# A change to a kernel

A Trainium2 kernel in Tile. Each change is traced through the code before it is run; then its result is given, and at the end why.

## The inputs

From the reference program:

~~~python
D_MODEL = 1024
BATCH = 1
SEQ = 1024
DEPTH = 4
CTX_LEN = 256
GRID_W = 64
N_MIXERS = 3
WIDTH = D_MODEL
POOL_WINDOWS = (2, 4, 8, 16)
N_POOL_GROUPS = 4
POOL_GROUP = WIDTH // N_POOL_GROUPS
HEAD_DIM = 64
N_HEADS = WIDTH // HEAD_DIM
WIN_ROWS_MAX = 8
WIN_COLS = 16
CONV_WIDTH = 3
EPS = 1e-6
N_POOL_LAYERS = (DEPTH + 2) // 3
N_NA_LAYERS = (DEPTH + 1) // 3
N_CONV_LAYERS = DEPTH // 3
kernel_name = "hybrid_pool_natten_shortconv_dit"
_drawn_inputs = setup_inputs
def setup_inputs(seed: int = 0) -> dict:
    key = jax.random.key(seed)
    ks = jax.random.split(key, 20)
    nrm = jax.random.normal
    d, w = D_MODEL, WIDTH
    return {
        "x": nrm(ks[0], (BATCH, SEQ, d), jnp.float32),
        "c": nrm(ks[1], (BATCH, d), jnp.float32),
        "ctx": nrm(ks[2], (BATCH, CTX_LEN, d), jnp.float32),
        "c_ctx": nrm(ks[3], (d,), jnp.float32),
        "norm_g": 1.0 + 0.02 * nrm(ks[4], (DEPTH, d), jnp.float32),
        "ada_w": 0.5 * d ** -0.5 * nrm(ks[5], (DEPTH, d, 3 * d), jnp.float32),
        "ada_b": 0.01 * nrm(ks[6], (DEPTH, 3 * d), jnp.float32),
        "pool_w_in": d ** -0.5 * nrm(ks[7], (N_POOL_LAYERS, d, 2 * w), jnp.float32),
        "pool_w_grp": POOL_GROUP ** -0.5 * nrm(ks[8], (N_POOL_LAYERS, N_POOL_GROUPS, POOL_GROUP, POOL_GROUP), jnp.float32),
        "pool_scale": 1.0 + 0.1 * nrm(ks[9], (N_POOL_LAYERS, w), jnp.float32),
        "pool_w_out": w ** -0.5 * nrm(ks[10], (N_POOL_LAYERS, w, d), jnp.float32),
        "na_w_in": d ** -0.5 * nrm(ks[11], (N_NA_LAYERS, d, 4 * w), jnp.float32),
        "na_rpb": 0.1 * nrm(ks[12], (N_NA_LAYERS, N_HEADS, 2 * WIN_ROWS_MAX - 1, 2 * WIN_COLS - 1), jnp.float32),
        "na_w_out": w ** -0.5 * nrm(ks[13], (N_NA_LAYERS, w, d), jnp.float32),
        "conv_w_in": d ** -0.5 * nrm(ks[14], (N_CONV_LAYERS, d, 4 * w), jnp.float32),
        "conv_dw": CONV_WIDTH ** -0.5 * nrm(ks[15], (N_CONV_LAYERS, CONV_WIDTH, w), jnp.float32),
        "conv_db": 0.01 * nrm(ks[16], (N_CONV_LAYERS, w), jnp.float32),
        "conv_w_out": w ** -0.5 * nrm(ks[17], (N_CONV_LAYERS, w, d), jnp.float32),
        "final_g": 1.0 + 0.02 * nrm(ks[18], (d,), jnp.float32),
    }
def setup_inputs(seed=0):
    import zlib
    import numpy as np
    out = dict(_drawn_inputs(seed))
    spreads = {}
    factors = {'ctx': 2.981,
     'norm_g': 4.291,
     'ada_b': 3.778,
     'na_rpb': 8.0,
     'conv_db': 64.0,
     'final_g': 8.147}
    for name, (base, spread) in spreads.items():
        noise = np.random.default_rng([zlib.crc32(name.encode()), seed]).standard_normal(out[name].shape)
        drawn = base * np.exp(spread * noise) if base else spread * noise
        out[name] = __import__('jax').numpy.asarray(drawn.astype(out[name].dtype))
    for name, factor in factors.items():
        out[name] = (out[name] * factor).astype(out[name].dtype)
    return out
~~~

## The kernel

This version passes the check below. Parts that the changes do not touch are left out, as marked.

~~~python
# ... lines 1 to 3 stand in the diff
import concourse.tile as tile
from concourse import mybir
from concourse.bass_utils import run_bass_kernel_spmd
F32 = mybir.dt.float32
F32R = mybir.dt.float32r
BF16 = mybir.dt.bfloat16
I32 = mybir.dt.int32
AF = mybir.ActivationFunctionType
ALU = mybir.AluOpType
E = mybir.EngineType
P = 128
D = 1024
KT = D // P
SEQ = 1024
CTX = 256
HALF = 512
ROWS = 16
GW = 64
HEADS = 16
HD = 64
CB = 8
NB = GW // CB
# ... lines 26 to 28 left out
MROWS = ROWS + 3 * CB
V_NG, V_AB, V_PS, V_CW, V_CB, V_FG = 0, 32, 128, 144, 168, 176
V_ALL = 184
class Net:
# ... lines 33 to 35 left out
    def nm(self, s):
        self.n += 1
        return f"{s}_{self.n}"
    def slot(self, shape, dt=F32):
        return self.pa.tile(shape, dt, tag="a", name=self.nm("a"))
    def small(self, shape, dt=F32, tag="sm", bufs=4):
        return self.pc.tile(shape, dt, tag=tag, name=self.nm(tag), bufs=bufs)
    def bank(self, shape=(P, HALF)):
        return self.pp.tile(list(shape), F32, tag="mm", name=self.nm("mm"), bufs=self.banks)
# ... lines 45 to 60 stand in the diff
        t = self.nc.tensor
        ks = list(ks)
        for k in ks:
            wh, wl = w(k)
            hh, hl = h(k)
            t.matmul(ps, wh, hh, start=(begin and k == ks[0]), stop=False)
            t.matmul(ps, wh, hl, start=False, stop=False)
            t.matmul(ps, wl, hh, start=False, stop=(end and k == ks[-1]))
    def wk(self, W):
        return lambda k: (W[0][:, k * P:(k + 1) * P], W[1][:, k * P:(k + 1) * P])
    def gemm(self, W, h, ch, ks=range(KT)):
        if ch not in h:
            self.flush()
        ps = self.bank()[:, :(CTX if ch == "c" else HALF)]
        self.mm3(ps, self.wk(W), lambda k: h[ch][k], ks)
        self.tick()
        return ps
    def later(self, delay, fn):
        self.hooks.append([delay, fn])
# ... lines 80 to 87 left out
    def ada_tile(self, l, conds, j, raw=None):
        nc = self.nc
        if raw is None:
            raw = self.pw.tile([P, 1024], F32, tag="raw", name=self.nm("raw"), bufs=2)
        nc.sync.dma_start(raw[:], self.i["ada"][l, j])
        for c in conds:
            junk = self.small([P, 1024], BF16, tag="junk", bufs=1)
            b = V_AB + 24 * l + j
            nc.vector.tensor_tensor_reduce(
                out=junk[:], in0=raw[:], in1=self.sil[c][:], scale=1.0, scalar=self.vec[:, b:b + 1],
                op0=ALU.mult, op1=ALU.add, accum_out=self.AB[l, c][1][:, j:j + 1])
    def gain(self, l, c, k0=0, k1=KT):
        A, m = self.AB[l, c]
        g = V_NG + 8 * l
        self.nc.vector.scalar_tensor_tensor(A[:, k0:k1], m[:, KT + k0:KT + k1], 1.0, self.vec[:, g + k0:g + k1],
                                            op0=ALU.add, op1=ALU.mult)
    def ada_all(self, l, x_parts, c_parts=()):
        for part in (1, 0, 2):
            conds = [c for c, ps in (("x", x_parts), ("c", c_parts)) if part in ps]
            if not conds:
                continue
            for k in range(KT):
                self.ada_tile(l, conds, part * KT + k)
                yield
            if part == 1:
                for c in conds:
                    self.gain(l, c)
        yield
    def background(self, n=None):
        for _ in range(self.bg_rate if n is None else n):
            while self.bg:
                try:
                    next(self.bg[0])
                    break
                except StopIteration:
                    self.bg.pop(0)
    def finish_background(self):
        while self.bg:
            self.background(1)
    def gate(self, l, c="x"):
        return self.AB[l, c][1][:, 2 * KT:3 * KT]
# ... lines 129 to 140 left out
    def rstd_tokens(self, st):
        acc, _, n = st
        nc = self.nc
        q = n // P
        ps = self.bank()
        for j in range(q):
            for s in range(2):
                nc.tensor.matmul(ps[:, j:j + 1], acc[:, s, j * P:(j + 1) * P], self.ones[:, 0:1], start=s == 0, stop=s == 1)
        v = self.small([P, 4], tag="nv", bufs=2)
        nc.vector.tensor_scalar(v[:, :q], ps[:, :q], 1.0 / D, EPS, op0=ALU.mult, op1=ALU.add)
        t = self.small([P, 4], I32, tag="nt", bufs=2)
        nc.vector.tensor_scalar(t[:, :q], v[:, :q].bitcast(I32), 1, None, op0=ALU.logical_shift_right)
        y = self.small([P, 4], tag="ny", bufs=4)
        nc.vector.tensor_scalar(y[:, :q].bitcast(I32), t[:, :q], -1.0, float(0x5F3759DF), op0=ALU.mult, op1=ALU.add)
        for _ in range(3):
            u = self.small([P, 4], tag="nu", bufs=2)
            nc.vector.tensor_tensor(u[:, :q], y[:, :q], y[:, :q], op=ALU.mult)
            nc.vector.scalar_tensor_tensor(u[:, :q], u[:, :q], -0.5, v[:, :q], op0=ALU.mult, op1=ALU.mult)
            y2 = self.small([P, 4], tag="ny", bufs=4)
            nc.vector.scalar_tensor_tensor(y2[:, :q], u[:, :q], 1.5, y[:, :q], op0=ALU.add, op1=ALU.mult)
            y = y2
        dg = self.slot([P, 4, P])
        for j in range(q):
            nc.vector.tensor_scalar(dg[:, j, :], self.ident[:], y[:, j:j + 1], None, op0=ALU.mult)
        return dg, n
    def rstd_spread(self, dg, n):
        bc = self.bank()
        for j in range(n // P):
            self.nc.tensor.matmul(bc[:, j * P:(j + 1) * P], self.ones[:], dg[:, j, :], start=True, stop=True)
        return bc[:, :n]
    def norm_later(self, xs, st, l, c, n, h, key, delays=(1, 1)):
        got = []
        self.later(delays[0], lambda: got.append(self.rstd_tokens(st)))
# ... lines 174 to 180 stand in the diff
        xh = self.pt.tile([P, HALF], F32, tag="t2", name=self.nm("xh"), bufs=3)[:, :n]
# ... lines 182 to 188 stand in the diff
            self.modulate_k(xs[k], rs, l, c, k, dst[k][0], dst[k][1], n)
        return dst
    def hparts(self, n=HALF):
        r = []
        if n == HALF:
            for k in range(KT):
                t = self.slot([P, 2, HALF], F32R)
                r.append((t[:, 0, :], t[:, 1, :]))
        else:
            for k in range(0, KT, 2):
                t = self.slot([P, 4, n], F32R)
                r += [(t[:, 0, :], t[:, 1, :]), (t[:, 2, :], t[:, 3, :])]
        return r
    def xtiles(self, n=HALF):
        r = []
        s = 1024 // n
        for k in range(0, KT, s):
            t = self.slot([P, s, n])
            r += [t[:, j, :] for j in range(s)]
        return r
    def stats(self, xs, n):
        st = self.sumsq_start(n)
# ... lines 211 to 228 stand in the diff
                self.sumsq_add(st, xn[k], k)
            yield ch, xn, st
    def old_from(self, src):
        def f(ch, k):
            t = self.pt.tile([P, HALF], F32, tag="t2", name=self.nm("xo"), bufs=3)
            if ch == "c":
                self.nc.sync.dma_start(t[:, :CTX], self.i["ctxT"][k])
                return t[:, :CTX]
            self.nc.sync.dma_start(t[:], src[k, :, ch * HALF:(ch + 1) * HALF])
            return t[:]
        return f
    POOL_ORDER = (6, 7, 4, 5, 2, 3, 0, 1)
    def pool_in(self, li, h, chunks, first=None):
        nc = self.nc
        win = self.i["pool_in"][li]
# ... lines 244 to 265 stand in the diff
                nc.gpsimd.memset(Uc[k][:, 16 + CTX:], 0.0)
            ps = first.get((t, ch)) if first is not None else None
            if ps is None:
                ps = self.gemm(W[t], h, ch)
            if kind == "g":
                nc.scalar.activation(y[k][ch], ps, AF.Silu)
            elif ch == "c":
                nc.scalar.activation(Uc[k][:, 16:16 + CTX], ps, AF.Copy)
            else:
                nc.scalar.activation(U[k][:, 16 + ch * HALF:16 + (ch + 1) * HALF], ps, AF.Copy)
        def weight(t, own=False):
            if t not in W:
                W[t] = self.weight(win[t[1] + (KT if t[0] == "g" else 0)], own=own)
        def mix(gi, ch, Wg):
            w = 2 << gi
            ks = (2 * gi, 2 * gi + 1)
            n = CTX if ch == "c" else HALF
            t0 = 0 if ch == "c" else ch * HALF
            if ch == "c":
                dt = self.slot([P, 4, CTX], F32R)
                dp = [(dt[:, 0, :], dt[:, 1, :]), (dt[:, 2, :], dt[:, 3, :])]
            else:
                dp = []
                for j in range(2):
                    dt = self.slot([P, 2, HALF], F32R)
                    dp.append((dt[:, 0, :], dt[:, 1, :]))
            for j, k in enumerate(ks):
# ... lines 293 to 296 left out
                while step < w:
                    length -= step
                    s = self.pt.tile([P, HALF + 16], F32, tag="S", name=self.nm("S"), bufs=2)
                    nc.gpsimd.tensor_tensor(s[:, :length], prev[:, off:off + length],
                                            prev[:, off + step:off + step + length], op=ALU.add)
                    prev, off = s, 0
                    step *= 2
                e, m = 16 * gi, w // 2 - 1
                if ch in (0, "c"):
                    nc.vector.tensor_tensor(prev[:, 0:m + 1], prev[:, 0:m + 1], self.edge[:, e:e + m + 1], op=ALU.mult)
                if ch in (1, "c") and m:
                    nc.vector.tensor_tensor(prev[:, n - m:n], prev[:, n - m:n], self.edge[:, e + 8:e + 8 + m], op=ALU.mult)
                d = self.pt.tile([P, HALF], F32, tag="t2", name=self.nm("d"), bufs=3)[:, :n]
                nc.vector.scalar_tensor_tensor(d, prev[:, :n], 1.0 / w, u[:, 16 + t0:16 + t0 + n],
                                               op0=ALU.mult, op1=ALU.subtract)
                self.split(dp[j][0], dp[j][1], d)
            def products():
                for j, k in enumerate(ks):
                    ps = self.bank()[:, :n]
                    self.mm3(ps, lambda kk: tuple(x[:, (2 * j + kk) * P:(2 * j + kk + 1) * P] for x in Wg),
                             lambda kk: dp[kk], range(2))
                    nc.vector.scalar_tensor_tensor(y[k][ch], ps, self.vec[:, V_PS + 8 * li + k:V_PS + 8 * li + k + 1],
# ... lines 319 to 358 stand in the diff
    def run(self):
        tc, nc = self.tc, self.nc
        self.bg, self.bg_rate, self.hooks = [], 2, []
        with tc.tile_pool(name="pc", bufs=1) as self.pc, \
# ... lines 363 to 374 stand in the diff
                self.bg = [self.ada_all(2, (0, 1, 2))]
                with tc.tile_pool(name="pt2", bufs=1) as self.pt, \
                        tc.tile_pool(name="pp2", bufs=1, space=bass.MemoryType.PSUM) as self.pp:
# ... lines 378 to 383 stand in the diff
                    self.rest(y)
    def consts(self):
        nc, i = self.nc, self.i
        self.vec = self.pc.tile([P, V_ALL], F32, name="vec")
        nc.sync.dma_start(self.vec[:], i["vecs"])
        self.ident = self.pc.tile([P, P], F32, name="ident")
        nc.sync.dma_start(self.ident[:], i["ident"])
        self.ones = self.pc.tile([P, P], F32, name="ones")
        nc.vector.memset(self.ones[:], 1.0)
        self.edge = self.pc.tile([P, 64], F32, name="edge")
        nc.sync.dma_start(self.edge[:], i["edge"])
# ... lines 395 to 402 stand in the diff
            self.AB[l, c] = (self.pc.tile([P, KT], F32, name=f"A{l}{c}"), self.pc.tile([P, 3 * KT], F32, name=f"M{l}{c}"))
    def scratch(self):
        d = self.dr
        self.x1 = d.tile([KT, P, SEQ], F32, name="x1")
        self.x2 = d.tile([KT, P, SEQ], F32, name="x2")
        self.x3 = d.tile([KT, P, SEQ], F32, name="x3")
        self.dq = [d.tile([2, HD, SEQ], F32R, name=f"dq{h}") for h in range(HEADS)]
        self.dk = [d.tile([2, HD, SEQ], F32R, name=f"dk{h}") for h in range(HEADS)]
        self.dkc = [d.tile([2, HD, CTX], F32R, name=f"dkc{h}") for h in range(HEADS)]
        self.dv = [d.tile([NB + 2, P, P], F32R, name=f"dv{h}") for h in range(HEADS)]
        self.dg = [d.tile([P, SEQ], F32, name=f"dgate{h}") for h in range(HEADS // 2)]
        self.dy = [d.tile([P, SEQ], F32, name=f"dy{h}") for h in range(HEADS // 2)]
        self.dmask = d.tile([2, MROWS, SEQ], F32R, name="dmask")
    def load_x(self, src, n, off=0):
        xs = self.xtiles(n)
# ... lines 418 to 462 stand in the diff
            nc.sync.dma_start(a[:MROWS, :], i["mask"][r])
            nc.scalar.activation(b[:MROWS, :], a[:MROWS, :], AF.Copy)
            nc.sync.dma_start(self.dmask[r].bitcast(F32), b[:MROWS, :].bitcast(F32))
        self.bg = [self.ada_all(0, (2,), (2,)), self.ada_all(1, (0, 1, 2), (0, 1))]
        self.bg_rate = 3
        y = self.pool_in(0, h, (0, 1, "c"), first)
        self.finish_background()
        self.bg_rate = 2
        yp = {"c": self.hparts(CTX), 0: self.hparts(), 1: self.hparts()}
        for k in self.POOL_ORDER:
            self.split(yp["c"][k][0], yp["c"][k][1], y[k]["c"])
        for p in range(2):
            for k in self.POOL_ORDER:
                for hf in range(2):
                    src = y[k][hf].rearrange("p (r b c) -> p b r c", r=8, b=NB)[:, 4 * p:4 * p + 4]
                    dst = [t.rearrange("p (b r c) -> p b r c", b=4, r=ROWS)[:, :, 8 * hf:8 * hf + 8, :] for t in yp[p][k]]
                    self.split(dst[0], dst[1], src)
        hn = {}
        for ch, xn, st in self.out_proj(i["pool_out"][0], yp, 0, ("c", 0, 1), self.old_from(i["xP"]), self.x1, self.POOL_ORDER):
            c = "c" if ch == "c" else "x"
            self.norm_later(xn, st, 1, c, CTX if ch == "c" else HALF, hn, ch)
        return hn
    def store_kq(self, part, hp, ch, ps):
        nc = self.nc
        n = CTX if ch == "c" else HALF
        t = self.slot([P, 2, HALF], F32R)
        if part == "k":
            nc.scalar.activation(t[:, 0, :n], ps, AF.Copy)
            nc.vector.tensor_tensor(t[:, 1, :n], ps, t[:, 0, :n].bitcast(F32), op=ALU.subtract)
        else:
            nc.scalar.activation(t[:, 0, :n], ps, AF.Copy, scale=HD ** -0.5)
            nc.vector.scalar_tensor_tensor(t[:, 1, :n], ps, HD ** -0.5, t[:, 0, :n].bitcast(F32),
                                           op0=ALU.mult, op1=ALU.subtract)
        for a in range(2):
            if ch == "c":
                d = self.dkc[2 * hp + a][:]
            else:
                d = (self.dk if part == "k" else self.dq)[2 * hp + a][:, :, ch * HALF:(ch + 1) * HALF]
            nc.sync.dma_start(d.rearrange("s d t -> d s t").bitcast(F32), t[a * HD:(a + 1) * HD, :, :n].bitcast(F32))
    def kq_steps(self, pairs, h):
        src = {"k": KT, "q": 0}
        tiles = [(p, hp) for hp in pairs for p in "kq"]
        W = {tiles[0]: self.weight(self.i["na_in"][src[tiles[0][0]] + tiles[0][1]])}
        for t, nxt in zip(tiles, tiles[1:] + [None]):
            part, hp = t
            for ch in ((0, 1, "c") if part == "k" else (0, 1)):
                if ch == 1 and nxt:
                    W[nxt] = self.weight(self.i["na_in"][src[nxt[0]] + nxt[1]])
                n = CTX if ch == "c" else HALF
                ps = self.bank()[:, :n]
                for k in range(KT):
                    self.mm3(ps, self.wk(W[t]), lambda q: h[ch][q], (k,), begin=k == 0, end=k == KT - 1)
                    if k == KT - 1:
                        self.store_kq(part, hp, ch, ps)
                    yield
    def na_first(self, h):
        nc, i = self.nc, self.i
        def v_block(Wv, q, c):
# ... lines 521 to 526 left out
            ps = self.bank()[:, :256]
# ... lines 528 to 530 left out
            nc.scalar.activation(t[:, :, 0, :], pv, AF.Copy)
            nc.vector.tensor_tensor(t[:, :, 1, :], pv, t[:, :, 0, :].bitcast(F32), op=ALU.subtract)
# ... lines 533 to 536 left out
        for q, cs in ((0, (8, 9, 0, 1, 2, 3)), (1, (8, 9, 0, 1, 2, 3)), (0, (4, 5, 6, 7)), (1, (4, 5, 6, 7)),
                      (2, (8, 9, 0, 1, 2, 3, 4, 5, 6, 7)), (3, (8, 9, 0, 1, 2, 3, 4, 5, 6, 7))):
            if q not in Wv:
                Wv[q] = [self.weight(i["na_v"][q, s], own=q == 1) for s in range(2)]
            for n, c in enumerate(cs):
                v_block(Wv[q], q, c)
                if n % 2:
                    self.tick()
        for hp in range(KT):
            if hp == KT - 1:
                for _ in self.kq_steps((0,), h):
                    pass
            W = self.weight(i["na_in"][3 * KT + hp])
            t = self.slot([P, SEQ])
# ... lines 551 to 556 stand in the diff
        lo = self.pt.tile([P, 6, 256], F32R, name="ptlo")
        for t in (hi, lo):
            nc.gpsimd.memset(t[:, 0, P:2 * P].bitcast(F32), 0.0)
            nc.gpsimd.memset(t[:, 5, 0:P].bitcast(F32), 0.0)
        KK = HD + MROWS
        heads, qs, pairs, tiles = {}, {}, {}, {}
        ys = {}
        ld = lambda d, s: nc.sync.dma_start(d.bitcast(F32), s.bitcast(F32))
        def load(h):
            KA, KB = (self.slot([P, SEQ], F32R) for _ in range(2))
            KC = self.slot([P, 1024], F32R)
            V = self.slot([P, NB, P], F32R)
            bias = self.pt.tile([P, 384], F32, tag="bias", name=self.nm("bias"), bufs=2)
            ld(KA[0:HD], self.dk[h][0])
            ld(KA[HD:P], self.dk[h][0])
            ld(KC[0:HD, 0:CTX], self.dkc[h][0])
            ld(KC[HD:P, 0:CTX], self.dkc[h][0])
            ld(KB[0:HD], self.dk[h][1])
            ld(KB[HD:HD + MROWS], self.dmask[1])
            ld(KC[0:HD, CTX:2 * CTX], self.dkc[h][1])
# ... lines 577 to 613 left out
        def maximum(n):
# ... lines 615 to 626 left out
            nm = self.small([P, 1], tag="nmx", bufs=6)
            nc.vector.tensor_scalar(nm[:], mx[:, 0:1], mx[:, 1:2], -1.0, op0=ALU.max, op1=ALU.mult)
            tiles[n] = (lg, nm)
        def exponent(n):
            lg, nm = tiles[n]
# ... lines 632 to 636 left out
        def normalise(n):
# ... lines 638 to 640 left out
            rs = self.small([P, 1], tag="rsum", bufs=6)
            nc.vector.reciprocal(rs[:], sm[:])
            nc.gpsimd.tensor_scalar(pr[:, :L], pr[:, :L], rs[:], 1.0, op0=ALU.mult, op1=ALU.mult)
        def transpose(n):
            h, b = divmod(n, NB)
            mp, qi = divmod(b, 2)
            pr, _ = tiles[n]
# ... lines 648 to 650 left out
            order = [x for x in loc if x[0] <= 2 * mp + 1] + cx + [x for x in loc if x[0] > 2 * mp + 1]
            s0 = order[0][0] - (2 * mp - 1)
            nch = len(order)
            T = self.pp.tile([P, 1024], F32, tag="T", name=self.nm("T"), bufs=1)
# ... lines 655 to 664 left out
        def values(m):
            h, mp = divmod(m, 4)
            hp, a = divmod(h, 2)
            KC, V = heads[h][2:4]
            if a == 0 and mp == 0:
                pairs[hp] = self.slot([P, SEQ])
            O = pairs[hp]
            ops = self.pp.tile([P, 256], F32, tag="O", name=self.nm("O"), bufs=1)
            seq = [3, 4] + [s for s in (0, 1, 2, 5) if 0 <= (2 * mp - 1 + s if s < 5 else 2 * mp + 2) < NB]
            for n, s in enumerate(seq):
# ... lines 675 to 677 left out
                    v = V[:, 2 * mp - 1 + s if s < 5 else 2 * mp + 2, :]
                nc.tensor.matmul(ops[:], v, hi[:, s, :], start=(n == 0), stop=False)
                nc.tensor.matmul(ops[:], v, lo[:, s, :], start=False, stop=(n == len(seq) - 1))
            tt = self.small([P, 256], tag="junk", bufs=1)
            own, oth = slice(a * HD, (a + 1) * HD), slice((1 - a) * HD, (2 - a) * HD)
            nc.scalar.activation(tt[own, :], ops[oth, :], AF.Copy)
            nc.vector.tensor_tensor(O[own, mp * 256:(mp + 1) * 256], ops[own, :], tt[own, :], op=ALU.add)
            if mp == 3 and a == 1:
# ... lines 686 to 692 stand in the diff
        N = HEADS * NB
# ... lines 694 to 701 stand in the diff
            while due >= 1:
                due -= 1
                next(dense, None)
        for n in range(-3, N + 4):
            at(normalise, n + 1)
            at(maximum, n + 2)
            fill(1.25)
            if n % 2 == 0:
                at(lambda x: values(x // 2), n - 2)
            at(transpose, n)
            at(exponent, n + 2)
# ... lines 713 to 740 stand in the diff
        self.finish_background()
        h = {}
        for ch, xn, st in self.out_proj(i["conv_out"], y, 2, (0, 1), self.old_from(self.x2), self.x3):
            self.norm_later(xn, st, 3, "x", HALF, h, ch)
        y32 = self.pool_in(1, h, (0, 1))
        yp = {0: self.hparts(), 1: self.hparts()}
        for ch in (0, 1):
            for k in self.POOL_ORDER:
                self.split(yp[ch][k][0], yp[ch][k][1], y32[k][ch])
        def finish(xn, ch, rs):
            for k in range(KT):
                o = self.pt.tile([P, HALF], F32, tag="t2", name=self.nm("xh"), bufs=3)
                nc.vector.scalar_tensor_tensor(o[:], xn[k], self.vec[:, V_FG + k:V_FG + k + 1], rs, op0=ALU.mult, op1=ALU.mult)
                nc.sync.dma_start(self.out[k, :, ch * HALF:(ch + 1) * HALF], o[:])
        for ch, xn, st in self.out_proj(i["pool_out"][1], yp, 3, (0, 1), self.old_from(self.x3), None, self.POOL_ORDER):
            got = []
            self.later(1, lambda st=st, got=got: got.append(self.rstd_tokens(st)))
            self.later(1, lambda xn=xn, ch=ch, got=got: finish(xn, ch, self.rstd_spread(*got[0])))
        self.flush()
    def conv_in(self, h):
        nc, i = self.nc, self.i
        yp = {0: [], 1: []}
        for k in range(KT):
            z = self.pt.tile([P, SEQ + 2], F32, tag="U", name=self.nm("z"), bufs=3)
            nc.gpsimd.memset(z[:, 0:1], 0.0)
            nc.gpsimd.memset(z[:, SEQ + 1:SEQ + 2], 0.0)
            W = {q: self.weight(i["conv_in"][q * KT + k], own=k == 0) for q in ((1, 2, 3, 0) if k == 0 else (1, 2, 3))}
            cg, sg = self.slot([P, SEQ]), self.slot([P, SEQ])
            bg = {}
            def put(q, ch):
                s = slice(ch * HALF, (ch + 1) * HALF)
                ps = self.gemm(W[q], h, ch)
                if q == 0:
                    bg[ch] = ps
                elif q == 1:
                    nc.scalar.activation(cg[:, s], ps, AF.Copy)
                elif q == 2:
                    nc.vector.tensor_tensor(z[:, 1 + ch * HALF:1 + (ch + 1) * HALF], ps, cg[:, s], op=ALU.mult)
                else:
                    nc.scalar.activation(sg[:, s], ps, AF.Silu)
# ... lines 781 to 806 left out
    for gi in range(4):
# ... lines 808 to 813 left out
def _masks():
    r, b, c = np.meshgrid(np.arange(ROWS), np.arange(NB), np.arange(CB), indexing="ij")
    row = r.transpose(1, 0, 2).reshape(-1)
# ... lines 817 to 819 left out
    for q in range(ROWS):
        m[0, q] = row == q
        lo = min(max(q - 4, 0), ROWS - 8)
        m[1, q] = np.where((row >= lo) & (row < lo + 8), 0.0, NEG)
    kc = blk * CB + col
    for g in range(3):
        for q in range(CB):
            m[0, ROWS + g * CB + q] = (blk % 3 == g) & (col == q)
            for kb in range(NB):
# ... lines 829 to 832 left out
                lo = min(max(qb * CB + q - 8, 0), GW - 16)
                m[1, ROWS + g * CB + q, s] = np.where((kc[s] >= lo) & (kc[s] < lo + 16), 0.0, NEG)
    return m
def _ntiles(w, cols=P):
# ... lines 837 to 854 left out
def kernel(x, c, ctx, c_ctx, norm_g, ada_w, ada_b, pool_w_in, pool_w_grp, pool_scale, pool_w_out,
           na_w_in, na_rpb, na_w_out, conv_w_in, conv_dw, conv_db, conv_w_out, final_g):
    A = lambda t: np.asarray(t)
    xT = np.ascontiguousarray(A(x)[0].T).reshape(KT, P, SEQ)
# ... lines 859 to 867 left out
        "pool_in": np.stack([_ntiles(w) for w in A(pool_w_in)]),
# ... lines 869 to 873 left out
        "na_out": _ntiles(A(na_w_out)[0]),
# ... lines 875 to 890 left out
~~~

## The check

Each version is built for the chip and then run in the instruction-level simulator with its race detector on. The run must end, and the outputs must be finite and agree with the reference within bounds. A version can fail by a data race, a semaphore race, a deadlock, NaN or inf, wrong values, a read of memory that it has not written, or a refusal by the build. The simulator fills memory that was never written with NaN and refuses most reads of bytes that still belong to an earlier tile. Tile gives a tile its slot at its first write; tiles of one tag take their slots in the order in which the code first writes them, while other ready work may be reordered; a deadlock over slots is found when the kernel is built. The race detector takes semaphore waits and drains, with what follows from them, as order. Queue order serves between TensorE's matmuls and transposes, except in the row-tile case below; on another engine it does not order a compute instruction's write after an earlier compute instruction's read, whatever the distance. It also counts as data races, when nothing orders them, two engines on one PSUM bank and 32-partition quadrant, reads included; two matmuls from different row tiles of one tiling mode into one bank and quadrant; and two Pool instructions in which different Q7 cores both read or both write the same 16 partitions, the cores being counted from each operand's start partition. A wait on an engine's compute instruction covers its earlier compute instructions. Most reads of SBUF or PSUM bytes last written under another tensor's name are refused, padding included.

## Change 1, to the kernel above

~~~diff
--- before.py
+++ after.py
@@ -1,3 +1,4 @@
+import itertools
 import numpy as np
 import concourse.bacc as bacc
 import concourse.bass as bass
@@ -45,16 +46,16 @@
     def split(self, hi, lo, src, lo_engine=None):
         self.nc.scalar.activation(hi, src, AF.Copy)
         (lo_engine or self.nc.vector).tensor_tensor(lo, src, hi.bitcast(F32), op=ALU.subtract)
-    def weight(self, src, cols=1024, own=False):
+    def weight(self, src, c0=0, c1=1024, own=False):
         nc = self.nc
         raw = self.pw.tile([P, 1024], F32, tag="raw", name=self.nm("raw"), bufs=2)
-        nc.sync.dma_start(raw[:, :cols], src)
+        nc.sync.dma_start(raw[:, c0:c1], src[:, c0:c1])
         if own:
             hi, lo = self.slot([P, 1024], F32R), self.slot([P, 1024], F32R)
         else:
             hi = self.pw.tile([P, 1024], F32R, tag="whi", name=self.nm("whi"))
             lo = self.pw.tile([P, 1024], F32R, tag="wlo", name=self.nm("wlo"))
-        self.split(hi[:, :cols], lo[:, :cols], raw[:, :cols])
+        self.split(hi[:, c0:c1], lo[:, c0:c1], raw[:, c0:c1])
         self.background()
         return hi, lo
     def mm3(self, ps, w, h, ks, begin=True, end=True):
@@ -174,7 +175,7 @@
         def rest():
             h[key] = self.modulate(xs, self.rstd_spread(*got[0]), l, c, n)
         self.later(delays[1], rest)
-    def modulate_k(self, x, rs, l, c, k, hi, lo, n):
+    def modulate_k(self, x, rs, l, c, k, hi, lo, n, pool=False):
         nc = self.nc
         A, m = self.AB[l, c]
         A, B = A[:, k:k + 1], m[:, k:k + 1]
@@ -182,7 +183,7 @@
         nc.vector.tensor_tensor(xh, x, rs, op=ALU.mult)
         nc.scalar.activation(hi, xh, AF.Identity, bias=B, scale=A)
         nc.vector.tensor_scalar(xh, xh, A, B, op0=ALU.mult, op1=ALU.add)
-        (nc.gpsimd if k % 2 else nc.vector).tensor_tensor(lo, xh, hi.bitcast(F32), op=ALU.subtract)
+        (nc.gpsimd if pool or k % 2 else nc.vector).tensor_tensor(lo, xh, hi.bitcast(F32), op=ALU.subtract)
     def modulate(self, xs, rs, l, c, n):
         dst = self.hparts(n)
         for k in range(KT):
@@ -211,18 +212,18 @@
         for k in range(KT):
             self.sumsq_add(st, xs[k], k)
         return st
-    def out_proj(self, wsrc, y, l, chunks, xold, spill, order=range(KT)):
+    def out_proj(self, wsrc, y, l, chunks, xold, spill, order=range(KT), ks={}):
         nc = self.nc
-        order = list(order)
         for ch in chunks:
             n = CTX if ch == "c" else HALF
             xn = self.xtiles(n)
             st = self.sumsq_start(n)
             g = self.gate(l, "c" if ch == "c" else "x")
+            use = ks.get(ch, order)
             for k in range(KT):
-                W = self.weight(wsrc[k])
+                W = self.weight(wsrc[k], P * min(use), P * max(use) + P)
                 old = xold(ch, k)
-                ps = self.gemm(W, y, ch, order)
+                ps = self.gemm(W, y, ch, use)
                 nc.vector.scalar_tensor_tensor(xn[k], ps, g[:, k:k + 1], old, op0=ALU.mult, op1=ALU.add)
                 if spill is not None and ch != "c":
                     nc.sync.dma_start(spill[k, :, ch * HALF:(ch + 1) * HALF], xn[k])
@@ -244,22 +245,19 @@
         y, yct, U, Uc, W = {}, {}, {}, {}, {}
         if first is not None:
             W.update(first["W"])
-        def begin(gi):
-            for k in (2 * gi, 2 * gi + 1):
-                y[k] = {}
+        def put(t, ch):
+            kind, k = t
+            if kind == "u" and k not in U:
+                U[k] = self.pt.tile([P, 16 + SEQ + 16], F32, tag="U", name=self.nm("U"), bufs=3)
+                nc.gpsimd.memset(U[k][:, 0:16], 0.0)
+                nc.gpsimd.memset(U[k][:, 16 + SEQ:], 0.0)
+            if kind == "g" and k not in y:
                 sg = self.slot([P, 2, HALF])
-                for ch in (0, 1):
-                    y[k][ch] = sg[:, ch, :]
+                y[k] = {0: sg[:, 0, :], 1: sg[:, 1, :]}
                 if "c" in chunks:
                     if k // 4 not in yct:
                         yct[k // 4] = self.slot([P, 4, CTX])
                     y[k]["c"] = yct[k // 4][:, k % 4, :]
-        def begin_u(k):
-            U[k] = self.pt.tile([P, 16 + SEQ + 16], F32, tag="U", name=self.nm("U"), bufs=3)
-            nc.gpsimd.memset(U[k][:, 0:16], 0.0)
-            nc.gpsimd.memset(U[k][:, 16 + SEQ:], 0.0)
-        def put(t, ch):
-            kind, k = t
             if kind == "u" and ch == "c":
                 Uc[k] = self.pt.tile([P, 16 + CTX + 16], F32, tag="Uc", name=self.nm("Uc"), bufs=2)
                 nc.gpsimd.memset(Uc[k][:, 0:16], 0.0)
@@ -319,40 +317,26 @@
                                                    y[k][ch], op0=ALU.mult, op1=ALU.mult)
             return products
         tiles = lambda gi: [("u", 2 * gi), ("u", 2 * gi + 1), ("g", 2 * gi), ("g", 2 * gi + 1)]
+        todo = [t for gi in (3, 2, 1, 0) for t in tiles(gi)]
+        head = self.FIRST if first is not None else todo[:4]
+        for t in head:
+            weight(t, True)
+        for ch in chunks:
+            for t in head:
+                put(t, ch)
         mixes = []
-        late = ["c"] if "c" in chunks else []
-        begin(3)
-        begin_u(6)
-        begin_u(7)
-        for t in tiles(3):
-            weight(t, True)
-        for ch in (0, 1):
-            for t in tiles(3):
-                put(t, ch)
-        Wg = self.weight(self.i["pool_grp"][li, 3], 512)
-        mixes = [mix(3, ch, Wg) for ch in (0, 1)]
-        for gi in (2, 1, 0):
-            begin(gi)
-            for t in tiles(gi):
+        for t in todo:
+            kind, k = t
+            if t not in head:
                 weight(t)
-                if t[0] == "u":
-                    begin_u(t[1])
-                for ch in (0, 1):
+                for ch in chunks:
                     put(t, ch)
-                if gi == 2 and t == tiles(2)[1] and late:
-                    for t1 in tiles(3):
-                        put(t1, "c")
-                    mixes.append(mix(3, "c", Wg))
-                    for t1 in tiles(2)[:2]:
-                        put(t1, "c")
-                elif late and not (gi == 2 and t == tiles(2)[0]):
-                    put(t, "c")
-                if t == tiles(gi)[1 if late and gi == 2 else 0]:
-                    while mixes:
-                        mixes.pop(0)()
-                if t == tiles(gi)[1]:
-                    Wg = self.weight(self.i["pool_grp"][li, gi], 512)
-                    mixes += [mix(gi, ch, Wg) for ch in chunks]
+            if kind == "u" and k % 2 == 0 and t not in head:
+                while mixes:
+                    mixes.pop(0)()
+            if kind == "u" and k % 2 == 1:
+                Wg = self.weight(self.i["pool_grp"][li, k // 2], 0, 512)
+                mixes += [mix(k // 2, ch, Wg) for ch in chunks]
         while mixes:
             mixes.pop(0)()
         return y
@@ -363,12 +347,12 @@
                 tc.tile_pool(name="pw", bufs=3) as self.pw, \
                 tc.tile_pool(name="pa", bufs=35) as self.pa, \
                 tc.tile_pool(name="dr", bufs=1, space=bass.MemoryType.DRAM) as self.dr:
-            self.consts()
             self.scratch()
             with tc.manual_schedule(engines={E.PE}):
                 self.banks = 8
                 with tc.tile_pool(name="pp", bufs=1, space=bass.MemoryType.PSUM) as self.pp:
                     with tc.tile_pool(name="pt", bufs=2) as self.pt:
+                        self.consts()
                         h1 = self.layer0()
                         self.na_first(h1)
                 self.banks = 2
@@ -378,6 +362,7 @@
                     with tc.manual_schedule(engines={E.DVE, E.Activation, E.Pool}):
                         y = self.na_attend(h1)
                     self.finish_background()
+                self.bg_rate = 2
                 self.banks = 8
                 with tc.tile_pool(name="pp3", bufs=1, space=bass.MemoryType.PSUM) as self.pp, \
                         tc.tile_pool(name="pt3", bufs=2) as self.pt:
@@ -395,8 +380,12 @@
         self.sil = {}
         for c, r in (("x", 0), ("c", 1)):
             t = self.pc.tile([P, D], F32, name=f"sil_{c}") if c == "x" else self.slot([P, D])
-            nc.sync.dma_start(t[:], i["cc"][r:r + 1, :].to_broadcast([P, D]))
-            nc.scalar.activation(t[:], t[:], AF.Silu)
+            row = self.slot([1, D])
+            nc.sync.dma_start(row[:], i["cc"][r:r + 1, :])
+            for f in range(2):
+                ps = self.bank()
+                nc.tensor.matmul(ps[:], self.ones[0:1, :], row[:, f * HALF:(f + 1) * HALF], start=True, stop=True)
+                nc.scalar.activation(t[:, f * HALF:(f + 1) * HALF], ps[:], AF.Silu)
             self.sil[c] = t
         self.AB = {}
         for l, c in ((0, "x"), (0, "c"), (1, "x"), (1, "c"), (2, "x"), (3, "x")):
@@ -418,45 +407,52 @@
         for k in range(KT):
             self.nc.sync.dma_start(xs[k], src[k, :, off:off + n])
         return xs
+    FIRST = (("u", 6), ("u", 7), ("g", 6), ("g", 7), ("g", 4), ("g", 5))
     def layer0(self):
         nc, i = self.nc, self.i
         win = i["pool_in"][0]
-        tiles = [("u", 6), ("u", 7), ("g", 6), ("g", 7)]
+        tiles = self.FIRST
         first = {"W": {}}
-        h = {0: self.hparts()}
+        h = {0: self.hparts(), 1: self.hparts(), "c": self.hparts(CTX)}
         xs = {0: self.load_x(i["xT"], HALF, 0)}
         rs = self.rstd_spread(*self.rstd_tokens(self.stats(xs[0], HALF)))
         done = {t: 0 for t in tiles}
         self.bg_rate = 0
         for k in range(KT):
-            if k < 4:
+            for part in (0, 1):
+                self.ada_tile(0, ["x", "c"], part * KT + k, self.slot([P, 1024]))
+            for c in "xc":
+                self.gain(0, c, k, k + 1)
+            self.modulate_k(xs[0][k], rs, 0, "x", k, *h[0][k], HALF, True)
+            if k < len(tiles):
                 t = tiles[k]
-                first["W"][t] = self.weight(win[t[1] + (KT if t[0] == "g" else 0)], own=True)
+                first["W"][t] = self.weight(win[t[1] + (KT if t[0] == "g" else 0)], own=k < 4)
                 first[t, 0] = self.bank()
-            for part in (0, 1):
-                self.ada_tile(0, ["x"], part * KT + k, self.slot([P, 1024]))
-            self.gain(0, "x", k, k + 1)
-            self.modulate_k(xs[0][k], rs, 0, "x", k, *h[0][k], HALF)
             for t in tiles[:k + 1]:
                 ks = range(done[t], k + 1)
                 self.mm3(first[t, 0], self.wk(first["W"][t]), lambda q: h[0][q], ks, begin=done[t] == 0, end=k == KT - 1)
                 done[t] = k + 1
-            if k == 3:
+            if k == 4:
                 xs[1] = self.load_x(i["xT"], HALF, HALF)
                 st1 = self.stats(xs[1], HALF)
-            if k == 5:
+            if k == 6:
                 dg1 = self.rstd_tokens(st1)
-        h[1] = self.modulate(xs[1], self.rstd_spread(*dg1), 0, "x", HALF)
+        rs1 = self.rstd_spread(*dg1)
         for t in tiles:
             first[t, 1] = self.bank()
         for k in range(KT):
+            self.modulate_k(xs[1][k], rs1, 0, "x", k, *h[1][k], HALF)
             for t in tiles:
                 self.mm3(first[t, 1], self.wk(first["W"][t]), lambda q: h[1][q], (k,), begin=k == 0, end=k == KT - 1)
-        xs["c"] = self.load_x(i["ctxT"], CTX)
-        stc = self.stats(xs["c"], CTX)
-        for _ in self.ada_all(0, (), (0, 1)):
-            pass
-        self.norm_later(xs["c"], stc, 0, "c", CTX, h, "c")
+            if k == 1:
+                xs["c"] = self.load_x(i["ctxT"], CTX)
+                stc = self.stats(xs["c"], CTX)
+            if k == 4:
+                dgc = self.rstd_tokens(stc)
+            if k == 6:
+                rsc = self.rstd_spread(*dgc)
+        for k in range(KT):
+            self.modulate_k(xs["c"][k], rsc, 0, "c", k, *h["c"][k], CTX)
         for r in range(2):
             a = self.slot([P, SEQ])
             b = self.slot([P, SEQ], F32R)
@@ -551,6 +547,43 @@
             for ch in (0, 1):
                 nc.scalar.activation(t[:, ch * HALF:(ch + 1) * HALF], self.gemm(W, h, ch), AF.Silu)
             nc.sync.dma_start(self.dg[hp][:], t[:])
+    EARLY = range(6)
+    def y_rows(self, y, p):
+        t = self.slot([P, 2, HALF], F32R)
+        src = y.rearrange("p (b r c) -> p r b c", b=NB, r=ROWS)[:, 8 * p:8 * p + 8]
+        hi, lo = t[:, 0, :], t[:, 1, :]
+        self.split(hi.rearrange("p (r b c) -> p r b c", r=8, b=NB), lo.rearrange("p (r b c) -> p r b c", r=8, b=NB), src)
+        return hi, lo
+    def y_load(self, k):
+        t = self.slot([P, SEQ])
+        self.nc.sync.dma_start(t[:], self.dy[k][:])
+        return t
+    def x1_rows(self, ch, k):
+        t = self.slot([P, SEQ])
+        self.nc.sync.dma_start(t[:], self.x1[k])
+        o = self.slot([P, HALF])
+        self.nc.gpsimd.tensor_copy(o.rearrange("p (r b c) -> p r b c", r=8, b=NB),
+                                   t.rearrange("p (b r c) -> p r b c", b=NB, r=ROWS)[:, 8 * ch:8 * ch + 8])
+        return o[:]
+    def out_steps(self):
+        nc = self.nc
+        self.yp0 = []
+        self.share = self.xtiles()
+        w = self.i["na_out"]
+        n0, n1 = P * self.EARLY[0], P * self.EARLY[-1] + P
+        W = {0: self.weight(w[0], n0, n1)}
+        for n in range(KT):
+            if n + 1 < KT:
+                W[n + 1] = self.weight(w[n + 1], n0, n1)
+            ps = self.bank()
+            for k in self.EARLY:
+                if n == 0:
+                    self.yp0.append(self.y_rows(self.y_load(k), 0))
+                self.mm3(ps[:], self.wk(W[n]), lambda q: self.yp0[q], (k,), begin=k == self.EARLY[0], end=k == self.EARLY[-1])
+                if k == self.EARLY[-1]:
+                    old = self.x1_rows(0, n)
+                    nc.vector.scalar_tensor_tensor(self.share[n], ps[:], self.gate(1)[:, n:n + 1], old, op0=ALU.mult, op1=ALU.add)
+                yield
     def na_attend(self, hx):
         nc, i = self.nc, self.i
         hi = self.pt.tile([P, 6, 256], F32R, name="pthi")
@@ -686,7 +719,7 @@
                 sg = self.slot([P, SEQ])
                 nc.sync.dma_start(sg[:], self.dg[hp][:])
                 nc.gpsimd.tensor_tensor(O[:], O[:], sg[:], op=ALU.mult)
-                if hp < KT - 1:
+                if hp < KT - 2:
                     nc.sync.dma_start(self.dy[hp][:], O[:])
                 else:
                     ys[hp] = O
@@ -694,8 +727,9 @@
         def at(f, n):
             if 0 <= n < N:
                 f(n)
-        dense = self.kq_steps(range(1, KT), hx)
+        dense = itertools.chain(self.kq_steps(range(1, KT), hx), self.out_steps())
         due = 16.0
+        self.bg_rate = 0
         def fill(x):
             nonlocal due
             due += x
@@ -713,28 +747,22 @@
             at(remainder, n)
             at(logits, n + 3)
             fill(1.25)
+            if n % 5 == 4:
+                self.background(1)
         return ys
     def rest(self, ys):
         nc, i = self.nc, self.i
-        yp = {0: self.hparts(), 1: self.hparts()}
-        for k in range(KT):
-            if k not in ys:
-                ys[k] = self.slot([P, SEQ])
-                nc.sync.dma_start(ys[k][:], self.dy[k][:])
-            for p in range(2):
-                src = ys[k].rearrange("p (b r c) -> p r b c", b=NB, r=ROWS)[:, 8 * p:8 * p + 8]
-                dst = [t.rearrange("p (r b c) -> p r b c", r=8, b=NB) for t in yp[p][k]]
-                self.split(dst[0], dst[1], src)
+        late = [k for k in range(KT) if k not in self.EARLY]
+        yp = {0: dict(enumerate(self.yp0)), 1: {}}
+        for k in late + list(self.EARLY):
+            y = ys[k] if k in ys else self.y_load(k)
+            if k in late:
+                yp[0][k] = self.y_rows(y, 0)
+            yp[1][k] = self.y_rows(y, 1)
         def old1(ch, k):
-            t = self.slot([P, SEQ])
-            nc.sync.dma_start(t[:], self.x1[k])
-            o = self.pt.tile([P, HALF], F32, tag="t2", name=self.nm("xo"), bufs=3)
-            nc.gpsimd.tensor_copy(o.rearrange("p (r b c) -> p r b c", r=8, b=NB),
-                                  t.rearrange("p (b r c) -> p r b c", b=NB, r=ROWS)[:, 8 * ch:8 * ch + 8])
-            return o[:]
+            return self.share[k] if ch == 0 else self.x1_rows(ch, k)
         h = {}
-        for ch, xn, st in self.out_proj(i["na_out"], yp, 1, (0, 1), old1, self.x2):
-            self.finish_background()
+        for ch, xn, st in self.out_proj(i["na_out"], yp, 1, (0, 1), old1, self.x2, late + list(self.EARLY), {0: late}):
             self.norm_later(xn, st, 2, "x", HALF, h, ch)
         self.bg = [self.ada_all(3, (0, 1, 2))]
         y = self.conv_in(h)
~~~

### Trace

1. The diff, hunk by hunk.
- `import itertools`.
- `weight`: `cols` becomes the column range `c0:c1`; tags raw, whi, wlo.
- `modulate_k`: flag `pool` sends the subtract to GpSimd.
- `out_proj`: per-chunk `use` list, weight columns limited to `min(use)..max(use)`.
- `pool_in.put`: U, y and yct tiles are allocated lazily.
- `pool_in` loop: `head`/`todo` order, mixes popped at even "u" tiles; tags U (3), Uc (2), whi/wlo (3), mm.
- `run`: `consts()` moves inside pools pp and pt; `bg_rate = 2` before `rest`.
- `consts`: broadcast of `cc` through a K=1 matmul into an mm bank.
- `layer0`: six FIRST tiles, all of `h` preallocated, interleaved modulation; tag mm (8 banks), tag a (35).
- New `y_rows`, `y_load`, `x1_rows`, `out_steps`; reads dy, x1, AB[1,"x"].
- `na_attend`: dy stored for hp < 6, `dense` chained, background every fifth n.
- `rest`: late k first, `share` as the old value.

2. `consts`. `row` is [1, D], written by DMA before the matmul. `self.ones[0:1, :]` and `row` both start at partition 0, the output is [128, 512] fp32, one bank. `self.pp` and `self.banks = 8` exist at the new call site. Silu reads PSUM on ScalarE, which is legal. Closed.

3. mm banks in `layer0`, first loop. `manual_schedule(engines={E.PE})` is read here as keeping PE in code order. Allocations: consts 4 banks (freed by Silu), `rstd_tokens` ps (freed by `v`), `rs` (held until `modulate_k` at k=7), `first[t,0]` for k=0..5 (six banks). That is 7 held. At k=6 `rstd_tokens(st1)` takes the eighth and `v` frees it. Does `rstd_spread(*dg1)` find a bank? `rs` is released after k=7, and the eighth is free. Held after it: six `first[t,0]` and `rs1`, 7 banks.

4. mm banks, second loop. `first[t, 1] = self.bank()` runs for six tiles, each first written at k=0. Six plus six plus `rs1` is 13 against 8, so some `first[t,0]` must be freed first. Their readers are the activations in `put(t, 0)` inside `pool_in`, later in code but on ScalarE, which is not under manual schedule here. They depend only on the finished accumulation and a destination slot, not on later PE work. The passing code held 4+4 plus the short-lived spread bank, with `rs1` consumed before; now the freeing by early `put` is required. U tag: U6 and U7 need 2 of 3. `sg` for g6, g7, g4, g5 need four a-slots. With those, all six `first[t,0]` free.

5. After that: held are six `first[t,1]` (until k=7) and `rs1` (until `modulate_k` k=7), 7 banks. At k=4 `rstd_tokens(stc)` takes the eighth and frees it through `v`. At k=6 `rsc` takes the eighth. The k=7 matmuls need no new bank. The count fits exactly; later gemms for "c" get banks as `put(t,1)` drains.

6. Tag a at the boundary between loops: `sil_c` 1 (held until the background ada for layers 0 and 1), h[0] 8, own weights 4×2 = 8, xs[1] 4, `dg1` 1 (freed by the spread), four `sg`, h[1] growing to 8. Sum: 1+8+8+4+4 = 25 with h[1] empty. At k=1, xs["c"] adds 2; `dgc` 1. xs[1] slots free two k at a time. At k=7: 1+8+8+4 sg+8 h[1]+2 xs_c+1 xs[1] = 32, then h["c"] 4 while xs[1] frees: 35 at the end of the c modulation, falling as xs_c frees (first slot after k=3, when only 2 h["c"] slots are written). Peak 1+8+8+4+8 = 29, plus h_c 4 and xs_c 1 = 34. `sumsq_start` is left out, so its tiles are not counted. Tiles of one tag are first written in code order, so `sg` (code order after h[1], xs["c"], h["c"], mask tiles) cannot be written before them. This corrects step 4.

7. Consequence of that order. The first write of `sg` for g6 is `activation(y[k][ch], ps, AF.Silu)` in `put(("g",6), 0)`. It is tag a, so it follows the first write of every earlier tag-a tile in code: all h[1][k], `dgc`, h["c"]. h["c"] needs `rsc`, produced by PE matmuls in `rstd_spread(*dgc)` at k=6 of the second loop. So `first[g*,0]`, four banks, stay held until after `rsc`. U is a different tag, so `first[u6,0]` and `first[u7,0]` can free early.

8. Recount with that. Held: four g banks of chunk 0 and `rs1`, 5. Free: 3. At k=0 the PE writes `first[u6,1]`, `first[u7,1]`, `first[g6,1]`, taking all three. `first[g7,1]` needs a ninth. What can free one? `rs1` frees after `modulate_k` k=7 on xs[1]; these are DVE, ACT and Pool operations needing no PE. Their h[1][k] writes are tag a in code order: xs["c"] (DMA, after k=1) is no obstacle, but `dgc` is written after k=4, before h[1][5], and needs `rstd_tokens(stc)` matmuls into an mm bank, which comes after `first[g7,1]` in mm tag order. The first read of `rs1` at k=5 writes `xh` (tag t2, 3 buffers), and `xh` frees only after `hi`/`lo` of h[1][k] are written; k=5,6,7 could take three t2 slots, so `rs1` may free once k≤4 are done. That gives one bank: `first[g7,1]`. `first[g4,1]` and `first[g5,1]` still have none. `first[u*,1]` cannot finish, since the k=1..7 matmuls follow in PE order and need h[1][5..7] in any order.

9. The cycle closes: `first[g4,1]` waits for a bank; banks are held by `first[g*,0]`, whose readers write `sg`; `sg` follows `dgc` and h["c"] in tag a; `dgc` needs an mm bank that follows `first[g4,1]` in tag mm. In the passing code only g6 and g7 were held this way: two held plus four new is 6 of 8, which is why it built. The cycle is independent of timing.

10. Remaining places, briefly. Weights for g4, g5 (`own=k < 4` false) hold 2 of 3 whi slots through the "c" gemms, leaving one for `Wg`; the head puts precede it, so it resolves, though `Wg` for group 3 is held until the mixes popped at ("u",4), after `weight(u4)`, when g4 and g5 are free.

11. `out_steps` timing. `kq_steps` yields 7×(24+16) = 280 steps. `due` gains 2.5 per trip from 16, so step 281 falls at about trip 106, n ≈ 102. It loads dy[0..5] over the next six steps, by n ≈ 105. dy[5] is stored in `values` for h=11, mp=3, m=47, n−2 = 94, n=96. Written first. Total supply is 16 + 135×2.5 ≈ 353 against 280+48 = 328, so `share` completes. `rest` uses columns 768:1024 for `late` = [6, 7], matching `wk`; hp 6 and 7 come from `ys`. The sum `share + g·late` is the full projection.

12. Weighing. The attention-side changes close on the dy[5] timing and the step count. The fault met first is the slot cycle in the second loop of `layer0`: four g banks of chunk 0, held behind tag-a write order, leave too few of the 8 mm banks for six `first[t,1]`. It is certain on every schedule under the stated tag order, and the build is expected to report it as a deadlock.

Verdict before the run: it deadlocks (chance of passing: 14 in 100).

### Result

The version deadlocked.

~~~text
DeadlockException: Deadlock detected!
Tile Uc_263_1361 (needed by I-1362, InstMemset from kernel.py::263) is waiting for a slot of tag 'Uc' of pool 'pt' (bufs=2); all of that tag's slots are held by Uc_193_1011, Uc_195_1040.
Tile U_280_1456 (needed by I-1457, InstMemset from kernel.py::252) is waiting for a slot of tag 'U' of pool 'pt' (bufs=3); all of that tag's slots are held by U_186_988, U_187_992, U_260_1306.
Tile whi_249_1284 (needed by I-1286, InstActivation from kernel.py::47) is waiting for a slot of tag 'whi' of pool 'pw' (bufs=3); all of that tag's slots are held by whi_115_538, whi_202_1175, whi_98_457.
Tile mm_148_694 (needed by I-713, InstMatmult from kernel.py::67) is waiting for a slot of tag 'mm' of pool 'pp' (bufs=8); all of that tag's slots are held by mm_100_461, mm_117_542, mm_144_690, mm_145_691, mm_146_692, mm_147_693, mm_78_373, mm_89_414.
Tile raw_274_1444 (needed by I-1445, InstDMACopy from kernel.py::93) is waiting for a slot of tag 'raw' of pool 'pw' (bufs=2); all of that tag's slots are held by raw_248_1282, raw_271_1438.
If the tiles on a line above must be live at the same time, raise bufs= for their tag or give some of them another tag.
  line 914, in kernel: with tile.TileContext(nc) as tc:
~~~

## Trying a fix

Steps 7 to 9 found it. mm_148 is `first[g4,1]`; mm_144 to mm_147 are the four chunk-1 banks before it. mm_78, mm_89, mm_100 and mm_117 are the four chunk-0 gate banks, stuck behind `sg`. The gates need evacuation before the second loop.

~~~diff
--- before.py
+++ after.py
@@ -253,10 +253,11 @@
                 nc.gpsimd.memset(U[k][:, 16 + SEQ:], 0.0)
             if kind == "g" and k not in y:
-                sg = self.slot([P, 2, HALF])
-                y[k] = {0: sg[:, 0, :], 1: sg[:, 1, :]}
+                y[k] = first[k] if first is not None and k in first else self.halves()
                 if "c" in chunks:
                     if k // 4 not in yct:
                         yct[k // 4] = self.slot([P, 4, CTX])
                     y[k]["c"] = yct[k // 4][:, k % 4, :]
+            if kind == "g" and ch == 0 and first is not None and k in first:
+                return
             if kind == "u" and ch == "c":
                 Uc[k] = self.pt.tile([P, 16 + CTX + 16], F32, tag="Uc", name=self.nm("Uc"), bufs=2)
@@ -409,4 +410,7 @@
         return xs
     FIRST = (("u", 6), ("u", 7), ("g", 6), ("g", 7), ("g", 4), ("g", 5))
+    def halves(self):
+        t = self.slot([P, 2, HALF])
+        return {0: t[:, 0, :], 1: t[:, 1, :]}
     def layer0(self):
         nc, i = self.nc, self.i
@@ -439,4 +443,7 @@
                 dg1 = self.rstd_tokens(st1)
         rs1 = self.rstd_spread(*dg1)
+        for t in tiles[2:]:
+            first[t[1]] = self.halves()
+            nc.scalar.activation(first[t[1]][0], first.pop((t, 0)), AF.Silu)
         for t in tiles:
             first[t, 1] = self.bank()
~~~

The four gate tiles now precede `h[1]`, `dgc` and `h["c"]` in tag a, and their Silu needs only finished chunk-0 sums. Six chunk-1 banks plus `rs1` make 7, leaving the eighth for `dgc` and then `rsc`. Tag a reaches 33 after the context modulation and 35 with one pair of mask tiles, exactly its limit. The chief risk is a second fault in the attention or projection part, which this build never reached. Chance of passing: 70 in 100.

The patched version passed the check.

The run confirms that evacuating the four gate banks before the second loop clears the deadlock; the patched version was not run on a chip. The patch cures the fault. Six head tiles stay; the chunk 0 Silu moves ahead of `first[t, 1]`, holding four `sg` slots longer. The pass does not prove the slot totals. "needs only finished chunk-0 sums" is too narrow: each Silu also needs an `sg` slot, after `dg1` in tag a.

## Why change 1 failed

The check's rule decides it: tiles of one tag are first written in code order, so a bank's reader can wait on a tile of another tag. No line of the message names tag `a`; that link follows from this rule and the printed code, and the patch that passed bears it out. Before the change, `norm_later` left the `rstd_tokens` of chunk c to a later hook, and a `put` on a `first` bank calls no `gemm`, so the first `sg` writes came earlier. The bodies of `tick` and `flush`, which are read here as running the hooks, are left out. More banks are closed off: the Trainium skill, "PSUM — Partial Sum Buffer", gives 8 per partition.

On a chip. The build stops while the instructions are being ordered, so no program exists and nothing reaches a chip.

The trace in hindsight. Steps 7 to 9 decided it. Step 4, "all six `first[t,0]` free", is false: two free and four stay held. Step 5, "The count fits exactly", is false: four held plus six new is 10 of 8. Steps 6 to 8 corrected both. Step 9 is false about the passing code: g6 and g7 were not held this way there, since `norm_later` put the `rstd_tokens` of chunk c after the first `sg` writes, and four plus four banks fit the 8 in any case. The doubt in step 8 that `rs1` "may free" is settled, since it is not among the eight holders. Step 3 assumed that `manual_schedule` keeps PE in code order. Step 6 lacked the left-out `sumsq_start`; it also states two peaks, 35 and 34, and both count the four `sg` slots that the same step then places after `h["c"]`. In the patched version those slots do come first. Step 11 recounts correctly (280 steps, n=96, n≈102), and the patch does not touch those lines.

To carry over. When a change holds more PSUM accumulators open across a phase, count the held and the new banks against the slots of their tag, here 8. Where they do not fit, check for each bank that must be freed first that its reader's destination tile is not behind, in its tag's code order, a tile that itself needs one of the banks still waited for, or a later one.
